# The last 64-token sample tile folded onto 128 partitions for the final expert sum, second layer norm and output

A Trainium2 kernel in raw Bass, reviewed for correctness before it was run.

## The reference

~~~python
import jax, jax.numpy as jnp
from jax import lax
import numpy as np
D_MODEL = 1024
BATCH = 1
SEQ = 256
DEPTH = 1
DEC_BATCH = 8
DEC_SEQ = 8
PAST_LEN = 2048
PAGE_SIZE = 128
LRU_WIDTH = D_MODEL
LRU_HEADS = 16
LRU_BLOCK = LRU_WIDTH // LRU_HEADS
LRU_C = 8.0
CONV_A_WIDTH = 4
SC_WIDTH = D_MODEL
CONV_B_WIDTH = 3
IN_WIDTH = 2 * LRU_WIDTH + 3 * SC_WIDTH + 2 * D_MODEL
N_EXPERTS = 32
TOP_K = 4
D_FF = D_MODEL
SWIGLU_LIMIT = 7.0
SWIGLU_ALPHA = 1.702
MOE_BLOCK = 128
LN_EPS = 1e-5
DEEPNORM_ALPHA = (2.0 * DEPTH) ** 0.25
DEEPNORM_BETA = (8.0 * DEPTH) ** -0.25
kernel_name = "hawk_shortconv_moe_deepnorm_step"
def layernorm(x, g, b):
    xf = x.astype(jnp.float32)
    mu = jnp.mean(xf, axis=-1, keepdims=True)
    var = jnp.mean(jnp.square(xf - mu), axis=-1, keepdims=True)
    y = (xf - mu) * lax.rsqrt(var + LN_EPS) * g.astype(jnp.float32) + b.astype(jnp.float32)
    return y.astype(x.dtype)
def causal_dwconv(x, buf, w):
    width = w.shape[0]
    s = x.shape[1]
    xp = jnp.concatenate([buf.astype(x.dtype), x], axis=1)
    y = xp[:, 0:s] * w[0]
    for k in range(1, width):
        y = y + xp[:, k:k + s] * w[k]
    return y, xp[:, -(width - 1):]
def rglru(x, wa, ba, wx, bx, lam, h0):
    bsz, s, _ = x.shape
    xb = x.reshape(bsz, s, LRU_HEADS, LRU_BLOCK)
    r = jax.nn.sigmoid((jnp.einsum("bshi,hij->bshj", xb, wa).reshape(bsz, s, LRU_WIDTH) + ba).astype(jnp.float32))
    i = jax.nn.sigmoid((jnp.einsum("bshi,hij->bshj", xb, wx).reshape(bsz, s, LRU_WIDTH) + bx).astype(jnp.float32))
    log_a = -LRU_C * r * jax.nn.softplus(-lam.astype(jnp.float32))
    a = jnp.exp(log_a)
    b = jnp.sqrt(-jnp.expm1(2.0 * log_a)) * (i * x.astype(jnp.float32))
    b = b.at[:, 0].add(a[:, 0] * h0.astype(jnp.float32))
    def combine(left, right):
        a_l, b_l = left
        a_r, b_r = right
        return a_l * a_r, a_r * b_l + b_r
    _, h = lax.associative_scan(combine, (a, b), axis=1)
    return h.astype(x.dtype), h[:, -1].astype(x.dtype)
def moe_ffn(x, router_w, router_b, w_gu, b_gu, w_down, b_down):
    bsz, s, d = x.shape
    t = bsz * s
    x2 = x.reshape(t, d)
    logits = x2.astype(jnp.float32) @ router_w.astype(jnp.float32) + router_b.astype(jnp.float32)
    top_vals, top_idx = lax.top_k(logits, TOP_K)
    gates = jax.nn.softmax(top_vals, axis=-1).astype(x.dtype)
    n_assign = t * TOP_K
    flat_e = top_idx.reshape(n_assign).astype(jnp.int32)
    flat_tok = jnp.repeat(jnp.arange(t, dtype=jnp.int32), TOP_K)
    flat_w = gates.reshape(n_assign)
    order = jnp.argsort(flat_e)
    sorted_e = flat_e[order]
    counts = jnp.zeros((N_EXPERTS,), jnp.int32).at[flat_e].add(1)
    padded = (counts + MOE_BLOCK - 1) // MOE_BLOCK * MOE_BLOCK
    start = jnp.cumsum(counts) - counts
    end_pad = jnp.cumsum(padded)
    start_pad = end_pad - padded
    dest = start_pad[sorted_e] + jnp.arange(n_assign, dtype=jnp.int32) - start[sorted_e]
    n_blocks = -(-n_assign // MOE_BLOCK) + N_EXPERTS
    n_rows = n_blocks * MOE_BLOCK
    row_tok = jnp.full((n_rows,), t, jnp.int32).at[dest].set(flat_tok[order])
    row_w = jnp.zeros((n_rows,), x.dtype).at[dest].set(flat_w[order])
    block_e = jnp.minimum(
        jnp.searchsorted(end_pad, jnp.arange(n_blocks, dtype=jnp.int32) * MOE_BLOCK, side="right"),
        N_EXPERTS - 1)
    x_rows = jnp.concatenate([x2, jnp.zeros((1, d), x.dtype)], axis=0)[row_tok]
    x_rows = x_rows.reshape(n_blocks, MOE_BLOCK, d)
    def expert_block(args):
        xb, e = args
        gu = xb @ w_gu[e] + b_gu[e]
        gate = jnp.minimum(gu[:, :D_FF], SWIGLU_LIMIT)
        up = jnp.clip(gu[:, D_FF:], -SWIGLU_LIMIT, SWIGLU_LIMIT)
        h = (up + 1.0) * (gate * jax.nn.sigmoid(SWIGLU_ALPHA * gate))
        return h @ w_down[e] + b_down[e]
    y_rows = lax.map(expert_block, (x_rows, block_e)).reshape(n_rows, d)
    y = jax.ops.segment_sum(y_rows * row_w[:, None], row_tok, num_segments=t + 1)[:t]
    return y.reshape(bsz, s, d)
def hybrid_layer(x, h0, conv_a_buf, sc_buf, w_in, b_in, conv_a_w, conv_a_b, lru_wa, lru_ba, lru_wx, lru_bx,
                 lru_lambda, conv_b_w, w_out, ln1_g, ln1_b, router_w, router_b, w_gu, b_gu, w_down, b_down,
                 ln2_g, ln2_b):
    proj = x @ w_in + b_in
    splits = [LRU_WIDTH, 2 * LRU_WIDTH, 2 * LRU_WIDTH + SC_WIDTH, 2 * LRU_WIDTH + 2 * SC_WIDTH,
              2 * LRU_WIDTH + 3 * SC_WIDTH, 2 * LRU_WIDTH + 3 * SC_WIDTH + D_MODEL]
    xa, ga, b_gate, c_gate, v_sc, m_a, m_b = jnp.split(proj, splits, axis=-1)
    xa_c, conv_a_new = causal_dwconv(xa, conv_a_buf, conv_a_w)
    h, h_last = rglru(xa_c + conv_a_b, lru_wa, lru_ba, lru_wx, lru_bx, lru_lambda, h0)
    y_a = h * jax.nn.gelu(ga)
    u_c, sc_new = causal_dwconv(c_gate * v_sc, sc_buf, conv_b_w)
    y_b = b_gate * u_c
    mixed = (jax.nn.sigmoid(m_a) * y_a + jax.nn.sigmoid(m_b) * y_b) @ w_out
    x = layernorm(DEEPNORM_ALPHA * x + mixed, ln1_g, ln1_b)
    x = layernorm(DEEPNORM_ALPHA * x + moe_ffn(x, router_w, router_b, w_gu, b_gu, w_down, b_down), ln2_g, ln2_b)
    return x, h_last, conv_a_new, sc_new
def setup_inputs(seed: int = 0) -> dict:
    key = jax.random.key(seed)
    ks = jax.random.split(key, 26)
    nrm = lambda k, shape, scale: scale * jax.random.normal(k, shape, jnp.float32)
    u = jax.random.uniform(ks[9], (DEPTH, LRU_WIDTH), jnp.float32, 0.9, 0.999)
    a0 = u ** (1.0 / LRU_C)
    lru_lambda = jnp.log(a0) - jnp.log1p(-a0)
    return {
        "x_prompt": nrm(ks[0], (BATCH, SEQ, D_MODEL), 1.0),
        "x_sample": nrm(ks[1], (DEC_BATCH, DEC_SEQ, D_MODEL), 1.0),
        "state_rglru_h": nrm(ks[2], (DEPTH, DEC_BATCH, LRU_WIDTH), 0.5),
        "state_rglru_conv": nrm(ks[3], (DEPTH, DEC_BATCH, CONV_A_WIDTH - 1, LRU_WIDTH), 1.0),
        "state_shortconv": nrm(ks[4], (DEPTH, DEC_BATCH, CONV_B_WIDTH - 1, SC_WIDTH), 1.0),
        "w_in": nrm(ks[5], (DEPTH, D_MODEL, IN_WIDTH), D_MODEL ** -0.5),
        "b_in": nrm(ks[6], (DEPTH, IN_WIDTH), 0.02),
        "conv_a_w": nrm(ks[7], (DEPTH, CONV_A_WIDTH, LRU_WIDTH), CONV_A_WIDTH ** -0.5),
        "conv_a_b": nrm(ks[8], (DEPTH, LRU_WIDTH), 0.02),
        "lru_wa": nrm(ks[10], (DEPTH, LRU_HEADS, LRU_BLOCK, LRU_BLOCK), LRU_BLOCK ** -0.5),
        "lru_ba": nrm(ks[11], (DEPTH, LRU_WIDTH), 0.02),
        "lru_wx": nrm(ks[12], (DEPTH, LRU_HEADS, LRU_BLOCK, LRU_BLOCK), LRU_BLOCK ** -0.5),
        "lru_bx": nrm(ks[13], (DEPTH, LRU_WIDTH), 0.02),
        "lru_lambda": lru_lambda,
        "conv_b_w": nrm(ks[14], (DEPTH, CONV_B_WIDTH, SC_WIDTH), CONV_B_WIDTH ** -0.5),
        "w_out": nrm(ks[15], (DEPTH, D_MODEL, D_MODEL), DEEPNORM_BETA * D_MODEL ** -0.5),
        "ln1_g": 1.0 + nrm(ks[16], (DEPTH, D_MODEL), 0.02),
        "ln1_b": nrm(ks[17], (DEPTH, D_MODEL), 0.02),
        "router_w": nrm(ks[18], (DEPTH, D_MODEL, N_EXPERTS), D_MODEL ** -0.5),
        "router_b": nrm(ks[19], (DEPTH, N_EXPERTS), 0.01),
        "w_gu": nrm(ks[20], (DEPTH, N_EXPERTS, D_MODEL, 2 * D_FF), D_MODEL ** -0.5),
        "b_gu": nrm(ks[21], (DEPTH, N_EXPERTS, 2 * D_FF), 0.02),
        "w_down": nrm(ks[22], (DEPTH, N_EXPERTS, D_FF, D_MODEL), DEEPNORM_BETA * D_FF ** -0.5),
        "b_down": nrm(ks[23], (DEPTH, N_EXPERTS, D_MODEL), 0.02),
        "ln2_g": 1.0 + nrm(ks[24], (DEPTH, D_MODEL), 0.02),
        "ln2_b": nrm(ks[25], (DEPTH, D_MODEL), 0.02),
    }
def reference(x_prompt, x_sample, state_rglru_h, state_rglru_conv, state_shortconv, w_in, b_in, conv_a_w,
              conv_a_b, lru_wa, lru_ba, lru_wx, lru_bx, lru_lambda, conv_b_w, w_out, ln1_g, ln1_b, router_w,
              router_b, w_gu, b_gu, w_down, b_down, ln2_g, ln2_b):
    xp, xs = x_prompt, x_sample
    bp = x_prompt.shape[0]
    hp_l, cp_l, sp_l, hs_l, cs_l, ss_l = [], [], [], [], [], []
    for l in range(DEPTH):
        params = (w_in[l], b_in[l], conv_a_w[l], conv_a_b[l], lru_wa[l], lru_ba[l], lru_wx[l], lru_bx[l],
                  lru_lambda[l], conv_b_w[l], w_out[l], ln1_g[l], ln1_b[l], router_w[l], router_b[l],
                  w_gu[l], b_gu[l], w_down[l], b_down[l], ln2_g[l], ln2_b[l])
        h0 = jnp.zeros((bp, LRU_WIDTH), xp.dtype)
        ca0 = jnp.zeros((bp, CONV_A_WIDTH - 1, LRU_WIDTH), xp.dtype)
        cb0 = jnp.zeros((bp, CONV_B_WIDTH - 1, SC_WIDTH), xp.dtype)
        xp, hp, cp, sp = hybrid_layer(xp, h0, ca0, cb0, *params)
        xs, hs, cs, ss = hybrid_layer(xs, state_rglru_h[l], state_rglru_conv[l], state_shortconv[l], *params)
        hp_l.append(hp); cp_l.append(cp); sp_l.append(sp)
        hs_l.append(hs); cs_l.append(cs); ss_l.append(ss)
    return (xp, xs, jnp.stack(hp_l), jnp.stack(cp_l), jnp.stack(sp_l), jnp.stack(hs_l), jnp.stack(cs_l),
            jnp.stack(ss_l))
_drawn_inputs = setup_inputs
def setup_inputs(seed=0):
    import zlib
    import numpy as np
    out = dict(_drawn_inputs(seed))
    spreads = {}
    factors = {'lru_ba': 8.0,
     'lru_bx': 7.129,
     'router_b': 3.084,
     'b_gu': 8.0,
     'b_down': 6.379,
     'ln2_g': 2.85,
     'ln2_b': 2.807}
    for name, (base, spread) in spreads.items():
        noise = np.random.default_rng([zlib.crc32(name.encode()), seed]).standard_normal(out[name].shape)
        drawn = base * np.exp(spread * noise) if base else spread * noise
        out[name] = __import__('jax').numpy.asarray(drawn.astype(out[name].dtype))
    for name, factor in factors.items():
        out[name] = (out[name] * factor).astype(out[name].dtype)
    return out
~~~

## The kernel before

This version passed the check below.

Parts that the change does not touch are left out, as marked.

~~~python
from contextlib import ExitStack
import concourse.bass as bass
from concourse import mybir
P = 128
D = 1024
KC = D // P
SEQ, DB, DS = 256, 8, 8
NS = DB * DS
T = SEQ + NS
TILES = [(0, P), (P, P), (2 * P, NS)]
IN_W = 7 * D
NP = 7 * KC
RING = 4
SLOTS, UNITS = 11, 6
HALVED = (0, 1, 2, 4, 10)
SLOT_OF = (2, 0, 1, 4, 3, 5, 6, 7, 8, 9, 10)
FREED, SPLIT = SLOTS, SLOTS + 4
WIDE = 4 * D
LOOP = 14
ALONE = (0, LOOP, LOOP + 2)
AHEAD, FIRST_X = 3, 3
NE, TOPK, FF = 32, 4, 1024
ROWS = 64
MAX_EXTRA = T * TOPK // ROWS
NB = (T + ROWS - 1) // ROWS
HALF = 512
ALPHA = 2.0 ** 0.25
EPS = 1e-5
LIMIT, SW_ALPHA = 7.0, 1.702
XA, GA, BG, CG, V, MA, MB = range(7)
ORDER = [XA, CG, V, GA, BG, MA, MB]
CAW, CAB, LBA, LBX, LAM, CBW, BIN = 0, 32, 40, 48, 56, 64, 88
NPRM = BIN + 7 * KC
ALU = mybir.AluOpType
ACT = mybir.ActivationFunctionType
AX_X = mybir.AxisListType.X
# ... lines 37 to 41 left out
XB, TB, CB = 2, 3, (4, 6, 4)
LAST_SUMS = ((1, 6), (0, 4), (2, 2))
T_ORDER = (2, 0, 1)
XT_BANK = {2: 5, 0: 0, 1: 2}
LG_BANK = {2: 4, 0: 5, 1: 0}
EARLY = {4: 2, 5: 3, 6: 0, 7: 1}
PREV, LIST = LOOP - 1, 24
LOWEST, HIGHEST = -3.0e38, 3.0e38
# ... lines 50 to 56 left out
def hybrid_layer(nc, x_prompt, x_sample, state_h, state_conv, state_sc, w_in, b_in, conv_a_w,
# ... lines 58 to 62 left out
    with ctx:
        def sb(name, shape, dt=F32):
            return ctx.enter_context(nc.sbuf_tensor(name, shape, dt))
        def sem(name):
            return ctx.enter_context(nc.semaphore(name))
        base = -(-nc.sbuf_base // 32) * 32
        size = (nc.sbuf_usable_end - base) // 32 * 32
        ctx.enter_context(nc.sbuf_tensor("arena", [P, size // 4], F32))
        slot = 4 * WIDE
        XT, X1 = SLOTS * slot, SLOTS * slot + 12 * D
        MID = X1 + 12 * D
        MID_SIZE = 10 * D
# ... lines 75 to 141 left out
        PS = ctx.enter_context(nc.psum_tensor("PS", [P, 8, HALF], F32))
        tiles = place("tiles", [P, 12 * T + 2 * P], 5 * slot)
        bgt, cgt, vt, gel, tma, tmb, xc, tr, ti, rr, aa, sq = (tiles[:, i * T:(i + 1) * T] for i in range(12))
        wcur = tiles[:, 12 * T:12 * T + 2 * P].rearrange("p (a n) -> p a n", a=2)
        hh = rr
        uc = cgt
        xa_p, xa_s = xa_pad[:, 0:259], xa_pad[:, 259:347].rearrange("p (b s) -> p b s", b=DB)
        cv_p, cv_s = cv_pad[:, 0:258], cv_pad[:, 258:338].rearrange("p (b s) -> p b s", b=DB)
        def halves(ap):
            return ap.rearrange("p (a n) -> p a n", a=2)
        def pr(t):
            return t[:, 0:SEQ]
        def sm(t):
            return t[:, SEQ:T].rearrange("p (b s) -> p b s", b=DB)
        mid = place("mid", [P, MID_SIZE // 4], MID)
        xg_sb, xgT_f = (mid[:, i * HALF:(i + 1) * HALF] for i in range(2))
        ys = place("ys", [P, 2, HALF], MID + 8 * HALF, F32R)
        ys_last = place("ys_last", [P, 2, HALF], (2 * SLOT_OF[UNITS * NE % SLOTS] + 1) * 2 * WIDE + 4 * D, F32R)
        def y_rows(a, low, to=ys):
            first = ROWS * (a ^ low)
            return to[first:first + ROWS, a, :]
        th = mid[:, 4 * HALF:5 * HALF]
        hT_f = th
        xgT = xgT_f.rearrange("p (j a r) -> p j a r", j=4, a=2)
        hT = hT_f.rearrange("p (j a r) -> p j a r", j=4, a=2)
        th_last = xg_sb
        hT_last = th_last.rearrange("p (j a r) -> p j a r", j=4, a=2)
        gm, up = PS[:, 0, :], PS[:, 1, :]
        pos4 = mid[:, 5 * HALF - 3 * P:5 * HALF].rearrange("p (t a h e) -> p t a h e", t=3, a=2, h=2)
        rat = [0]
        def route(n):
            rat[0] += n
            assert rat[0] <= D
            return x_tok[:, 2, rat[0] - n:rat[0]]
# ... lines 176 to 216 left out
        top_ok, exp_ok = sem("top_ok"), sem("exp_ok")
        mask_ok, rank_done, gate_ok = sem("mask_ok"), sem("rank_done"), sem("gate_ok")
        consts_r, cnt_done, pad_ok = sem("consts_r"), sem("cnt_done"), sem("pad_ok")
        pos_ok, pos_turned, posT_ok = sem("pos_ok"), sem("pos_turned"), sem("posT_ok")
        tab_ok, tab_done, items_ok = sem("tab_ok"), sem("tab_done"), sem("items_ok")
        oh_ok, oh_first = sem("oh_ok"), sem("oh_first")
        xg_half, tx_half, xgT_half = sem("xg_half"), sem("tx_half"), sem("xgT_half")
        xg_done, xg_ok, tx_done, xgT_ok = (sem(n) for n in ("xg_done", "xg_ok", "tx_done", "xgT_ok"))
        spread_done, ohT_ok = sem("spread_done"), sem("ohT_ok")
        used = sem("used")
        gm_ok, th_ok, h_ok, ht_done, hT_ok, yhi_ok, ylo_ok = (
            sem(n) for n in ("gm_ok", "th_ok", "h_ok", "ht_done", "hT_ok", "yhi_ok", "ylo_ok"))
        c_done, c_taken = sem("c_done"), sem("c_taken")
        rg_done, rg_ok = sem("rg_done"), sem("rg_ok")
        out_ok, out_sem, so_out = sem("out_ok"), sem("out_sem"), sem("so_out")
        sum_ok, mean_ok, square_ok, spread2_ok, root_ok = (
            sem(n) for n in ("sum_ok", "mean_ok", "square_ok", "spread2_ok", "root_ok"))
        dve_own, dve_end = sem("dve_own"), sem("dve_end")
        block = ctx.enter_context(nc.Block())
        win_v = w_in[0].rearrange("(k p) n -> p k n", p=P)
        wout_v = w_out[0].rearrange("(k p) n -> p k n", p=P)
        def out_rows(j):
            return ring[:, (4, 7, 16, 17)[j], :].rearrange("p (k n) -> p k n", k=2)
        HALF_K = KC // 2
        out_hi = place("out_hi", [P, HALF_K, D], 10 * slot, F32R)
        out_lo = place("out_lo", [P, HALF_K, D], slot, F32R)
        out2_hi = place("out2_hi", [P, HALF_K, D], 9 * slot, F32R)
        out2_lo = place("out2_lo", [P, HALF_K, D], 8 * slot, F32R)
        def half_of(n, h):
            if n == 0:
                return ring[:, 5 + h, :]
            if n == 4 and h == 0:
                return x_tok[:, 0:2, :].rearrange("p a n -> p (a n)")
            return ring[:, 2 * SLOT_OF[n % SLOTS] + h, :]
        def rows_at(n):
            return [half_of(n, k // 2)[:, k % 2 * D:(k % 2 + 1) * D] for k in range(4)]
        mix_s = place("mix_s", [P, 2, 2, HALF_K, P], X1, F32R)
        mix2_hi = place("mix2_hi", [P, 2, HALF_K, P], 7 * slot + 8 * D, F32R)
        mix2_lo = place("mix2_lo", [P, KC, T], MID, F32R)
        def mix_of(t, ks=slice(0, HALF_K)):
            return mixT[:, ks, t * P:(t + 1) * P]
        ln2g, ln2b = half_of(UNITS * NE, 0)[:, 0:D], half_of(UNITS * NE, 0)[:, D:2 * D]
# ... lines 259 to 272 left out
        def _(sp):
# ... lines 274 to 285 left out
            def load_unit(n, e=None):
                k, src = rows_of_unit(n, e)
                h = 2 * SLOT_OF[n % SLOTS]
                sp.dma_start(ring[:, h:h + 2, :].rearrange("p h (j n) -> p (h j) n", j=k // 2), src)\
                  .then_inc(unit_in[n % SLOTS], 16)
            def load_half(n, j):
                k, src = rows_of_unit(n, None)
# ... lines 293 to 299 left out
            for src, n in ((conv_a_w, 32), (conv_a_b, 8), (lru_ba, 8), (lru_bx, 8), (lru_lambda, 8), (conv_b_w, 24)):
                v = src[0] if n > 8 else src
                sp.dma_start(vrows[rows:rows + n, 0, :], v.rearrange("a (c p) -> (a c) p", p=P)).then_inc(prm_in, 16)
                rows += n
            sp.dma_start(vrows[0:7 * KC, 1, :], b_in.rearrange("a (c p) -> (a c) p", p=P)).then_inc(prm_in, 16)
# ... lines 305 to 314 left out
            def load_bias(a):
                for h in range(2):
# ... lines 317 to 319 left out
                    sp.dma_start(bias_raw[rows, 2 * HALF:3 * HALF],
                                 b_down[0, :, a * HALF:(a + 1) * HALF]).then_inc(bias_in, 16)
            def load_out(j):
                sp.dma_start(out_rows(j), wout_v[:, 2 * j:2 * j + 2, :]).then_inc(wout_in[j], 16)
# ... lines 324 to 336 left out
            sp.dma_start(rw[:, :, :], router_w[0].rearrange("(k p) e -> p k e", p=P)).then_inc(misc_in, 16)
            sp.dma_start(rb[:, 0:NE], router_b[0:1, :].to_broadcast([P, NE])).then_inc(misc_in, 16)
            sp.dma_start(ln_g, ln1_g[0:1, :].to_broadcast([P, D])).then_inc(ln_in, 16)
            for j in range(2, 4):
                sp.wait_ge(lo_ok, NP - 6 + 2 * j)
                load_out(j)
            sp.wait_ge(proj_done, NP)
            sp.dma_start(ln_b, ln1_b[0:1, :].to_broadcast([P, D])).then_inc(ln_in, 16)
            load_unit(6)
            load_unit(3)
# ... lines 347 to 364 left out
            for n in range(SLOTS, UNITS * (LOOP + 2)):
                sp.wait_ge(used, n - SLOTS + 1)
                if n == FREED:
                    load_half(n, 1).then_inc(unit_in[0], 16)
# ... lines 369 to 376 left out
            with sp.If(n_loop > 1):
                with sp.Fori(1, n_loop) as it:
                    for s in range(2):
                        e = sp.value_load(items[0:1, 0, ds(2 * it + (s + 1), 1)], min_val=0, max_val=NE - 1)
                        for u in range(UNITS):
                            j = UNITS * s + u
                            before = (j - SLOTS if j >= SLOTS else
                                      j - 2 * UNITS if j >= 2 * UNITS - SLOTS else j + SLOTS - 2 * UNITS)
                            sp.wait_ge(used, it * (2 * UNITS) + (UNITS * LOOP + before + 1))
                            load_unit(UNITS * LOOP + j, e)
            for n in range(UNITS * (LOOP + 2), UNITS * NE - 2):
                sp.wait_ge(used, n_more * (2 * UNITS) + (n - SLOTS + 1))
                load_unit(n)
            for n in range(UNITS * NE - 2, UNITS * NE):
                sp.wait_ge(used, n_more * (2 * UNITS) + (n - SLOTS + 1))
                for h in range(2):
                    load_half(n, h).then_inc(last_in[n % 2 * 2 + h], 16)
            sp.wait_ge(used, n_more * (2 * UNITS) + (UNITS * NE - SLOTS + 1))
            sp.dma_start(ln2g, ln2_g[0:1, :].to_broadcast([P, D])).then_inc(ln2_in, 16)
            sp.dma_start(ln2b, ln2_b[0:1, :].to_broadcast([P, D])).then_inc(ln2_in, 16)
            for q, (t, _) in enumerate(LAST_SUMS):
                t0, n = TILES[t]
                sp.wait_ge(out_ok, q + 1)
                dst = y_prompt[0, t0:t0 + n, :] if t < 2 else y_sample.rearrange("b s d -> (b s) d")
                sp.dma_start(dst, x1[0:n, t, :]).then_inc(out_sem, 16)
            sp.wait_ge(out_sem, 48)
        @block.gpsimd
        def _(pool):
            pool.memset(ident[:, :], 0.0).then_inc(pool_own, 1)
            pool.memset(upper[:, :], 1.0).then_inc(pool_own, 1)
            pool.memset(ones[:, :], 1.0).then_inc(const_ok, 1)
            pool.wait_ge(pool_own, 2)
            pool.affine_select(out=ident[:, :], in_=ident[:, :], compare_op=ALU.not_equal, fill=1.0,
                               base=0, pattern=[[-1, P]], channel_multiplier=1).then_inc(const_ok, 1)
            pool.affine_select(out=upper[:, :], in_=upper[:, :], compare_op=ALU.is_gt, fill=0.0,
                               base=0, pattern=[[1, P]], channel_multiplier=-1).then_inc(const_ok, 1)
            pool.memset(wab, 0.0).then_inc(zero_ok, 1)
            pool.memset(rb[:, NE:], 0.0).then_inc(pad_ok, 1)
            pool.iota(iota, pattern=[[1, ROWS]], base=1, channel_multiplier=0,
                      allow_small_or_imprecise_dtypes=True).then_inc(const_ok, 1)
            pool.iota(row_no[:, :], pattern=[[0, 1]], base=0, channel_multiplier=1,
                      allow_small_or_imprecise_dtypes=True).then_inc(const_ok, 1)
        @block.scalar
        def _(act):
            def split_high(q):
                act.wait_ge(raw_in[q % RING], 16 * (q // RING + 1))
                if q >= RING:
                    act.wait_ge(proj_done, q - RING + 1)
                act.activation(w_hi[:, q % RING], raw[:, q % RING], ACT.Copy).then_inc(hi_ok, 1)
            act.dma_start(x_tok[0:NS, 2, :], x_sample.rearrange("b s d -> (b s) d")).then_inc(x_in[2], 16)
            for k in range(KC):
                if k == FIRST_X:
                    split_high(0)
                act.wait_ge(x_turned, k + 1)
                act.activation(x_hi[:, k, :], PS[:, k, 0:T], ACT.Copy).then_inc(proj_taken, 1)
            for q in range(1, AHEAD):
                split_high(q)
            act.wait_ge(prm_turned, 1)
            act.activation(prm, PS[:, 6, 0:NPRM], ACT.Copy).then_inc(gates_taken, 1)
            act.wait_ge(st_turned, 1)
            act.activation(stT, PS[:, 7, 0:KC * 48].rearrange("p (k r) -> p k r", k=KC), ACT.Copy)\
               .then_inc(gates_taken, 1)
            split_high(AHEAD)
            act.wait_ge(prm_ok, 1)
            act.activation(spt[:, 0, :], spt[:, 1, :], ACT.Exp, scale=-1.0).then_inc(prm_ok, 1)
            for q in range(NP):
                c, j = q // 7, q % 7
# ... lines 444 to 453 left out
                if j == 3 and c in EARLY:
                    k = EARLY[c]
                    act.wait_ge(wout_in[k // 2], 16)
                    act.activation(out_hi[:, k, :], out_rows(k // 2)[:, k % 2, :], ACT.Copy).then_inc(outhi_ok, 1)
                if j == 4 and c == KC - 1:
                    act.wait_ge(wcur_ok, KC)
                    act.wait_ge(block_ok, HALF_K + 1)
                    for t in range(2):
                        act.activation(mix_s[:, t, 0], mix_of(t), ACT.Copy).then_inc(mixhi_ok, 1)
                act.wait_ge(proj_done, q + 1)
                ps = PS[:, j % 6, 0:T]
                if m == XA:
                    act.wait_ge(xa_free, c + 1)
                    act.activation(xa_p[:, 3:259], pr(ps), ACT.Identity, bias=bias)
                    act.activation(xa_s[:, :, 3:11], sm(ps), ACT.Identity, bias=bias).then_inc(proj_taken, 1)
                elif m in (CG, V, BG):
                    if m == CG and c > 0:
                        act.wait_ge(merged_ok, c)
                    act.activation({CG: cgt, V: vt, BG: bgt}[m], ps, ACT.Identity, bias=bias).then_inc(proj_taken, 1)
                elif m == GA:
                    act.activation(gel, ps, ACT.Gelu_apprx_tanh, bias=bias).then_inc(proj_taken, 1)
                else:
                    dst, o = (tma, c) if m == MA else (tmb, KC + c)
                    if m == MA:
                        act.wait_ge(block_ok, c + 1)
                    act.activation(dst, ps, ACT.Tanh, bias=bhalf[:, o:o + 1], scale=0.5).then_inc(proj_taken, 1)
                if j == 6:
                    act.wait_ge(gates_done, 2 * c + 2)
# ... lines 482 to 485 left out
                    act.wait_ge(gates_taken, 2 * c + 4)
                    act.activation(tr, tr, ACT.Tanh, bias=sp2[:, c:c + 1], scale=sp2[:, c:c + 1]).then_inc(t_ok, 1)
                    act.wait_ge(t_ok, c + 1)
                    act.activation(sq, tr, ACT.Sqrt).then_inc(sq_ok, 1)
            def turned(q):
# ... lines 491 to 495 left out
                else:
                    src = PS[:, b, :].rearrange("p (k m) -> p k m", m=n)
                act.activation(xT[:, :, t0:t0 + n], src, ACT.Copy).then_inc(x1T_ok, 1)
            for k in range(HALF_K):
                act.wait_ge(wout_in[2 + k // 2], 16)
                act.activation(out2_hi[:, k, :], out_rows(2 + k // 2)[:, k % 2, :], ACT.Copy).then_inc(out2hi_ok, 1)
            act.wait_ge(block_ok, KC + 1)
            for t in range(2):
                act.activation(mix2_hi[:, t], mix_of(t, slice(HALF_K, KC)), ACT.Copy).then_inc(mix2hi_ok, 1)
            act.wait_ge(wout_done, 1)
            act.activation(x1[0:NS, 2, HALF:D], PS[64:64 + NS, 4, :], ACT.Copy).then_inc(shifted, 1)
            for q, t in enumerate(T_ORDER):
                n = TILES[t][1]
                act.wait_ge(var_ok, q + 1)
                act.activation(mv[0:n, t, 3:4], mv[0:n, t, 2:3], ACT.Sqrt).then_inc(std_ok, 1)
                if q == 1:
                    turned(0)
# ... lines 513 to 524 left out
            def take_xg(count):
                act.wait_ge(xg_done, count)
                act.activation(xg_sb, PS[:, XB, :], ACT.Copy).then_inc(xg_ok, 1)
            def take_xgT(count):
                act.wait_ge(tx_done, count)
                act.activation(xgT_f, PS[:, TB, :], ACT.Copy).then_inc(xgT_ok, 1)
            act.wait_ge(xg_done, 1)
            act.activation(xg_sb[:, 0:2 * P], PS[:, XB, 0:2 * P], ACT.Copy).then_inc(xg_half, 1)
            act.activation(xg_sb[:, 2 * P:], PS[:, XB, 2 * P:], ACT.Copy).then_inc(xg_ok, 1)
            act.wait_ge(tx_half, 1)
            act.activation(xgT_f[:, 0:2 * P], PS[:, TB, 0:2 * P], ACT.Copy).then_inc(xgT_half, 1)
            act.wait_ge(tx_done, 1)
            act.activation(xgT_f[:, 2 * P:], PS[:, 7, 2 * P:], ACT.Copy).then_inc(xgT_ok, 1)
            act.wait_ge(pos_turned, 1)
            act.activation(posT4[:, :], PS[:, 6, 0:T], ACT.Copy).then_inc(posT_ok, 1)
            act.wait_ge(so_ok, 1)
            row = 0
            for dst, n in ((h_prompt[0], 1), (h_sample[0], 8), (conv_prompt[0, 0], 3),
                           (conv_sample[0].rearrange("b j d -> (b j) d"), 24), (sc_prompt[0, 0], 2),
                           (sc_sample[0].rearrange("b j d -> (b j) d"), 16)):
                act.dma_start(dst, so_rows[row:row + n, :]).then_inc(so_out, 16)
                row += n
            def one_expert(i, it):
                act.wait_ge(gm_ok, 2 * it + (i + 1))
                act.activation(th, gm, ACT.Tanh, scale=SW_ALPHA / 2).then_inc(th_ok, 1)
                if i + 1 < NE:
                    take_xg(2 * it + (rows_in(i) + 1))
                act.wait_ge(ht_done, 2 * it + (i + 1))
                act.activation(hT_f, PS[:, TB, :], ACT.Copy, scale=0.5).then_inc(hT_ok, 1)
                if i + 1 < NE:
                    take_xgT(2 * it + (rows_in(i) + 1))
                act.wait_ge(used, 2 * UNITS * it + UNITS * (i + 1))
                for a in range(2):
                    act.activation(y_rows(a, 0), PS[64 * a:64 * a + 64, XB, :], ACT.Copy).then_inc(yhi_ok, 1)
            for i in range(LOOP):
                one_expert(i, 0)
            act.wait_ge(items_ok, 1)
            n_loop = act.value_load(pairs[0:1, 0:1], min_val=1, max_val=1 + MAX_EXTRA // 2)
            n_more = act.value_load(pairs[0:1, 1:2], min_val=0, max_val=MAX_EXTRA // 2)
            with act.Fori(0, n_loop) as it:
                for i in range(LOOP, LOOP + 2):
                    one_expert(i, it)
            take_xg(2 * n_more + rows_in(LOOP + 2))
            take_xgT(2 * n_more + rows_in(LOOP + 2))
            for i in range(LOOP + 2, NE - 2):
                one_expert(i, n_more)
            i, twice = NE - 1, 2 * n_more
            act.wait_ge(gm_ok, twice + i)
            act.activation(th, gm, ACT.Tanh, scale=SW_ALPHA / 2).then_inc(th_ok, 1)
            take_xg(twice + rows_in(i))
            act.wait_ge(ht_done, twice + i)
            act.activation(hT_f, PS[:, TB, :], ACT.Copy, scale=0.5).then_inc(hT_ok, 1)
            take_xgT(twice + rows_in(i))
            act.wait_ge(gm_ok, twice + (i + 1))
            act.activation(th_last, gm, ACT.Tanh, scale=SW_ALPHA / 2).then_inc(th_ok, 1)
            act.wait_ge(ht_done, twice + (i + 1))
            act.activation(th_last, PS[:, TB, :], ACT.Copy, scale=0.5).then_inc(hT_ok, 1)
            act.wait_ge(rg_ok, 2)
            for s, (missing, bank) in enumerate(((2, XB), (0, 1))):
                act.wait_ge(used, 2 * UNITS * n_more + (UNITS * NE - missing))
                for a in range(2):
                    rows = slice(64 * a, 64 * a + 64)
                    act.activation(y_rows(a, 0, (ys, ys_last)[s]), PS[rows, bank, :], ACT.Copy, scale=row_gate[rows, s, s:s + 1])\
                       .then_inc(yhi_ok, 1)
            for q, (t, _) in enumerate(LAST_SUMS):
                n = TILES[t][1]
                act.wait_ge(sum_ok, q + 1)
                act.activation(mean[0:n, t:t + 1], total[0:n, t:t + 1], ACT.Copy, scale=-1.0 / D).then_inc(mean_ok, 1)
                act.wait_ge(mean_ok, q + 1)
                act.activation(squares[0:n, :], y_acc[0:n, t, :], ACT.Square, bias=mean[0:n, t:t + 1],
                               accum_out=square[0:n, t:t + 1]).then_inc(square_ok, 1)
            act.wait_ge(spread2_ok, 1)
            act.activation(root, spread, ACT.Sqrt).then_inc(root_ok, 1)
            act.wait_ge(so_out, 96)
        @block.tensor
        def _(pe):
            mm = pe.matmul
            def keep_warm(n, bank):
                for _ in range(n):
                    mm(PS[:, bank, :], ones_r[:, :], bias4[:, 0, :], start=True, stop=True)
            def keep_busy(n, bank):
                for _ in range(n):
                    mm(PS[:, bank, 0:P], ones[:, :], ones[:, :], start=True, stop=True)
            pe.wait_ge(const_ok, 1)
            keep_busy(12, 7)
            pe.wait_ge(const_ok, 5)
            def turn_tokens(t, k):
                t0, n = TILES[t]
                return pe.transpose(PS[:, k, t0:t0 + n], x_tok[0:n, t, k * P:(k + 1) * P], ident[0:n, 0:n])
# ... lines 614 to 631 left out
            for q in range(NP):
# ... lines 633 to 645 left out
                if j == 6:
# ... lines 647 to 649 left out
                    for a in range(2):
                        mm(PS[:, 6 + a, 0:T], wcur[:, a, :], xc, start=True, stop=True).then_inc(gates_done, 1)
            pe.wait_ge(proj_taken, KC + 7 * KC)
            def project(k):
# ... lines 654 to 686 left out
            for a in range(2):
                project_split(0, a, True).then_inc(wout_done, 1)
            for ks in (range(2), range(2, HALF_K)):
                for a in range(2):
# ... lines 691 to 796 left out
            def one_expert(i, it):
# ... lines 798 to 852 left out
                if i > 0:
                    pe.wait_ge(c_taken, 6 * it + (3 * i + 1))
                    sum_up(0)
                add_down_bias(s, XB)
                pe.wait_ge(hT_ok, 2 * it + (i + 1))
                for u in range(2):
# ... lines 859 to 861 left out
                    for j in range(4):
                        for a in range(2):
                            last = mm(PS[64 * a:64 * a + 64, XB, :], hT[:, j, u, :],
                                      w[j][:, a * HALF:(a + 1) * HALF],
                                      start=False, stop=(u == 1 and j == 3))
                    last.then_inc(used, 1)
            for i in range(LOOP):
                one_expert(i, 0)
# ... lines 870 to 881 left out
            def gate_up(n):
                for u in range(4):
                    w = unit(n + u, n_more)
                    for j in range(2):
                        for b in range(2):
                            for a in range(2):
                                last = mm(PS[64 * a:64 * a + 64, b, :], xgT[:, 2 * (u % 2) + j, u // 2, :],
                                          w[2 * j + b][:, a * HALF:(a + 1) * HALF],
                                          start=False, stop=(u == 3 and j == 1))
                    last.then_inc(used, 1)
            def spread(s):
                mm(PS[:, TB, 0:T], chosen(s), posT4[:, :], start=True, stop=True).then_inc(spread_done, 1)
            def down(w, h, u, rows, bank):
                for j in rows:
                    for a in range(2):
# ... lines 897 to 906 left out
            gather_gates()
            pe.wait_ge(c_taken, 6 * n_more + 3 * (i - 1))
            pe.wait_ge(ohT_ok, twice + (i - 1))
            combine(2, 1, CB[2])
# ... lines 911 to 918 left out
            turn_x(xg_sb, tx_done)
            pe.wait_ge(c_taken, 6 * n_more + (3 * (i - 1) + 1))
            combine(0, 1, CB[0])
            pe.wait_ge(xgT_ok, twice + rows_in(i))
            gate_up(n + 4)
            spread(1)
            add_down_bias(0, XB)
            down(unit(n + 8, n_more), hT, 0, range(4), XB).then_inc(used, 1)
            pe.wait_ge(ohT_ok, twice + (i + 1))
            pe.wait_ge(h_ok, twice + (i + 1))
            turn_h(th_last, ht_done)
            down(unit(n + 9, n_more), hT, 1, range(4), XB).then_inc(used, 1)
            add_down_bias(1, 1)
            pe.wait_ge(hT_ok, twice + (i + 1))
            for u in range(2):
                w = rows_at(n + 10 + u)
                for half in range(2):
                    pe.wait_ge(last_in[2 * u + half], 16)
                    last = down(w, hT_last, u, (2 * half, 2 * half + 1), 1)
                last.then_inc(used, 1)
            def last_sums(s, a):
                for t, bank in LAST_SUMS:
                    t0, n = TILES[t]
                    last = mm(PS[0:n, bank + a, :], onehotT[:, s, t0:t0 + n], (ys, ys_last)[s][:, a, :],
                              start=(s == 0), stop=(s == 1))
                    if s == 1 and a == 1:
                        last.then_inc(c_done, 1)
            pe.wait_ge(ylo_ok, twice + i)
            pe.wait_ge(c_taken, 6 * n_more + 3 * i)
            last_sums(0, 0)
            last_sums(0, 1)
            for a in range(2):
                pe.wait_ge(ylo_ok, 2 * n_more + (NE + a))
                last_sums(1, a)
        @block.vector
        def _(dve):
            link = Chain(dve, dve_own)
            dve.memset(xa_p[:, 0:3], 0.0).then_inc(xa_free, 1)
            link(dve.memset(cv_p[:, 0:2], 0.0))
            def split_low(q):
                dve.wait_ge(hi_ok, q + 1)
                dve.tensor_tensor(w_lo[:, q % RING], raw[:, q % RING], w_hi[:, q % RING].bitcast(F32),
                                  ALU.subtract).then_inc(lo_ok, 1)
            dve.wait_ge(const_ok, 3)
            dve.tensor_copy(upper_r[:, :], upper[:, :])
            dve.tensor_copy(ones_r[:, :], ones[:, :]).then_inc(consts_r, 1)
            for k in range(KC):
                if k == FIRST_X:
                    split_low(0)
                dve.wait_ge(proj_taken, k + 1)
# ... lines 969 to 994 left out
            def par(col, c):
                return prm[:, ds(c + col, 1)]
            def stt(out, in0, scalar, in1, op0, op1):
                return dve.scalar_tensor_tensor(out=out, in0=in0, scalar=scalar, in1=in1, op0=op0, op1=op1)
            def bias_low(c, a):
# ... lines 1000 to 1004 left out
            def out_low(c, h):
                k, cols = EARLY[c], slice(h * HALF, (h + 1) * HALF)
                dve.wait_ge(outhi_ok, c - 3)
                dve.tensor_tensor(out_lo[:, k, cols], out_rows(k // 2)[:, k % 2, cols],
                                  out_hi[:, k, cols].bitcast(F32), ALU.subtract).then_inc(outlo_ok, 1)
            def constants():
                dve.memset(items[0:1, :, :], 0.0).then_inc(zero_ok, 1)
# ... lines 1012 to 1247 left out
            def take_row_gates(s):
                dve.wait_ge(rg_done, s + 1)
                dve.tensor_copy(row_gate[:, s, :], PS[:, TB, T:T + 2]).then_inc(rg_ok, 1)
            def scaled_low(s, count, bank, to):
                for a in range(2):
                    rows = slice(64 * a, 64 * a + 64)
# ... lines 1254 to 1258 left out
            def one_expert(i, it, before, row, following):
# ... lines 1260 to 1262 left out
                if i + 1 < NE:
                    dve.wait_ge(xg_done, 2 * it + rows_in(i))
                    pick(1 - s, *following)
                dve.wait_ge(used, 2 * UNITS * it + (UNITS * i + 4))
                dve.tensor_scalar(gm, gm, LIMIT, None, ALU.min).then_inc(gm_ok, 1)
                link(dve.tensor_scalar(up, up, LIMIT, -LIMIT, ALU.min, ALU.max))
                if i > 0:
                    dve.wait_ge(spread_done, 2 * it + (i + 1))
                    dve.tensor_scalar(onehotT[:, s, :], PS[:, TB, 0:T], row, None, ALU.is_equal).then_inc(ohT_ok, 1)
                dve.wait_ge(th_ok, 2 * it + (i + 1))
                link(stt(th, th, 1.0, gm, ALU.add, ALU.mult))
                stt(th, up, 1.0, th, ALU.add, ALU.mult).then_inc(h_ok, 1)
                if i == NE - 3:
                    take_row_gates(0)
                if i == 0:
                    dve.wait_ge(spread_done, 1)
                    dve.tensor_scalar(onehotT[:, s, :], PS[:, CB[1], 0:T], row, None, ALU.is_equal).then_inc(ohT_ok, 1)
                    dve.wait_ge(gate_ok, 1)
                    dve.wait_ge(items_ok, 1)
                    dve.wait_ge(used, 5)
                for q, t in enumerate((2, 1, 0)):
                    count = 6 * it + (3 * i + q + 1)
                    last = begin(t) if i == 0 else add(t, before, count, CB[t])
                    last.then_inc(c_taken, 1)
            for i in range(LOOP):
                one_expert(i, 0, i - 1, row_at[:, 0:1], (i + 1,))
# ... lines 1289 to 1306 left out
            def activate(s, units, count, h):
                dve.wait_ge(used, 2 * UNITS * n_more + units)
                dve.tensor_scalar(gm, gm, LIMIT, None, ALU.min).then_inc(gm_ok, 1)
                link(dve.tensor_scalar(up, up, LIMIT, -LIMIT, ALU.min, ALU.max))
                dve.wait_ge(spread_done, count)
                dve.tensor_scalar(onehotT[:, s, :], PS[:, TB, 0:T], row_at[:, 0:1], None, ALU.is_equal)\
                   .then_inc(ohT_ok, 1)
                dve.wait_ge(th_ok, count)
                link(stt(h, h, 1.0, gm, ALU.add, ALU.mult))
                stt(h, up, 1.0, h, ALU.add, ALU.mult).then_inc(h_ok, 1)
            i, twice = NE - 1, 2 * n_more
            low_part(twice + (i - 1))
            dve.wait_ge(xg_done, twice + rows_in(i - 1))
            pick(1, i)
            activate(0, UNITS * (i - 1) + 4, twice + i, th)
            take_row_gates(1)
            for q, t in enumerate((2, 1, 0)):
                add(t, i - 2, 6 * n_more + (3 * (i - 1) + q + 1), CB[t]).then_inc(c_taken, 1)
            activate(1, UNITS * (i - 1) + 8, twice + (i + 1), th_last)
            scaled_low(0, twice + i, XB, ys)
            scaled_low(1, twice + NE, 1, ys_last)
            dve.memset(mv[NS:P, 2, :], 1.0)
            for q, (t, bank) in enumerate(LAST_SUMS):
                n = TILES[t][1]
                dve.wait_ge(c_done, 6 * n_more + (3 * (NE - 2) + q + 1))
                y = halves(y_acc[0:n, t, :])
                dve.scalar_tensor_tensor(out=y, in0=PS[0:n, bank:bank + 2, :], scalar=1.0, in1=y,
                                         op0=ALU.mult, op1=ALU.add, accum_out=total[0:n, t:t + 1]).then_inc(sum_ok, 1)
            dve.wait_ge(ln2_in, 32)
            for q, (t, _) in enumerate(LAST_SUMS):
                n = TILES[t][1]
                if q == 2:
                    dve.wait_ge(square_ok, 3)
                    dve.tensor_scalar(spread, square, 1.0 / D, EPS, ALU.mult, ALU.add).then_inc(spread2_ok, 1)
                dve.wait_ge(mean_ok, q + 1)
                last = stt(x1[0:n, t, :], y_acc[0:n, t, :], mean[0:n, t:t + 1], ln2g[0:n, :], ALU.add, ALU.mult)
            link = Chain(dve, dve_end)
            dve.wait_ge(root_ok, 1)
            link(dve.reciprocal(inverse, root))
            link(dve.tensor_tensor(newton, inverse, inverse, ALU.mult))
            link(dve.tensor_tensor(newton, newton, spread, ALU.mult))
            link(dve.tensor_scalar(newton, newton, -0.5, 1.5, ALU.mult, ALU.add))
            link(dve.tensor_tensor(inverse, inverse, newton, ALU.mult))
            for q, (t, _) in enumerate(LAST_SUMS):
                n = TILES[t][1]
                stt(x1[0:n, t, :], x1[0:n, t, :], inverse[0:n, t:t + 1], ln2b[0:n, :], ALU.mult, ALU.add)\
                    .then_inc(out_ok, 1)
_INS = ["x_prompt", "x_sample", "state_rglru_h", "state_rglru_conv", "state_shortconv", "w_in", "b_in", "conv_a_w",
        "conv_a_b", "lru_wa", "lru_ba", "lru_wx", "lru_bx", "lru_lambda", "conv_b_w", "w_out", "ln1_g", "ln1_b",
        "router_w", "router_b", "w_gu", "b_gu", "w_down", "b_down", "ln2_g", "ln2_b"]
_OUTS = [(1, SEQ, D), (DB, DS, D), (1, 1, D), (1, 1, 3, D), (1, 1, 2, D), (1, DB, D), (1, DB, 3, D), (1, DB, 2, D)]
def kernel(**inputs):
    import numpy as _np
    import concourse.bacc as _bacc
    from concourse import mybir as _mybir
    from concourse.bass_utils import run_bass_kernel_spmd as _run
    nc = _bacc.Bacc("TRN2", target_bir_lowering=False, num_devices=1, dynamic_dma_scratch_size=64)
    arrays, args = {}, []
    for name in _INS:
        a = _np.ascontiguousarray(inputs[name])
        arrays[f"in_{name}"] = a
        args.append(nc.dram_tensor(f"in_{name}", a.shape, _mybir.dt.from_np(a.dtype), kind="ExternalInput").ap())
    for i, shape in enumerate(_OUTS):
        args.append(nc.dram_tensor(f"out_{i}", shape, _mybir.dt.float32, kind="ExternalOutput").ap())
# ... lines 1371 to 1374 left out
~~~

## The change

The tail treats the 64 sample tokens as a 128 by 512 tile: columns 0–511 on partitions 0–63 and columns 512–1023 on partitions 64–127. This roughly halves the elements per partition in the final accumulate, square and normalise steps. Zero-padded one-hot operands send each column half to its own partitions of one PSUM bank, and a 0/1 `fold` matrix adds the two halves' sums and squares. Buffers go into a ring slot that has become free, the running sum is moved there by two early DMAs, and the sample store is split over two queues.

~~~diff
--- before.py
+++ after.py
@@ -156,8 +156,15 @@
         mid = place("mid", [P, MID_SIZE // 4], MID)
         xg_sb, xgT_f = (mid[:, i * HALF:(i + 1) * HALF] for i in range(2))
         ys = place("ys", [P, 2, HALF], MID + 8 * HALF, F32R)
         ys_last = place("ys_last", [P, 2, HALF], (2 * SLOT_OF[UNITS * NE % SLOTS] + 1) * 2 * WIDE + 4 * D, F32R)
+        free_slot = SLOT_OF[(UNITS * NE + 1) % SLOTS] * slot
+        onehot_f = place("onehot_f", [P, 2, 3 * NS], free_slot, F32R)
+        fold = place("fold", [P, P], free_slot + 4 * 6 * NS)
+        y_f = place("y_f", [P, HALF], free_slot + 2 * D)[:, :]
+        x_f = place("x_f", [P, HALF], free_slot + 4 * D)[:, :]
+        ln2g_f = place("ln2g_f", [P, HALF], free_slot + 6 * D)[:, :]
+        ln2b_f = place("ln2b_f", [P, HALF], free_slot + 8 * D)[:, :]
         def y_rows(a, low, to=ys):
             first = ROWS * (a ^ low)
             return to[first:first + ROWS, a, :]
         th = mid[:, 4 * HALF:5 * HALF]
@@ -228,14 +235,17 @@
             sem(n) for n in ("gm_ok", "th_ok", "h_ok", "ht_done", "hT_ok", "yhi_ok", "ylo_ok"))
         c_done, c_taken = sem("c_done"), sem("c_taken")
         rg_done, rg_ok = sem("rg_done"), sem("rg_ok")
         out_ok, out_sem, so_out = sem("out_ok"), sem("out_sem"), sem("so_out")
+        y_f_in, onehot_f_ok, folded = sem("y_f_in"), sem("onehot_f_ok"), sem("folded")
         sum_ok, mean_ok, square_ok, spread2_ok, root_ok = (
             sem(n) for n in ("sum_ok", "mean_ok", "square_ok", "spread2_ok", "root_ok"))
         dve_own, dve_end = sem("dve_own"), sem("dve_end")
         block = ctx.enter_context(nc.Block())
         win_v = w_in[0].rearrange("(k p) n -> p k n", p=P)
         wout_v = w_out[0].rearrange("(k p) n -> p k n", p=P)
+        def sample_half(a):
+            return y_sample.rearrange("b s d -> (b s) d")[:, a * HALF:(a + 1) * HALF]
         def out_rows(j):
             return ring[:, (4, 7, 16, 17)[j], :].rearrange("p (k n) -> p k n", k=2)
         HALF_K = KC // 2
         out_hi = place("out_hi", [P, HALF_K, D], 10 * slot, F32R)
@@ -393,14 +403,21 @@
                     load_half(n, h).then_inc(last_in[n % 2 * 2 + h], 16)
             sp.wait_ge(used, n_more * (2 * UNITS) + (UNITS * NE - SLOTS + 1))
             sp.dma_start(ln2g, ln2_g[0:1, :].to_broadcast([P, D])).then_inc(ln2_in, 16)
             sp.dma_start(ln2b, ln2_b[0:1, :].to_broadcast([P, D])).then_inc(ln2_in, 16)
+            sp.wait_ge(used, n_more * (2 * UNITS) + (UNITS * NE - SLOTS + 2))
+            for a in range(2):
+                rows, cols = slice(64 * a, 64 * a + 64), slice(a * HALF, (a + 1) * HALF)
+                sp.dma_start(ln2g_f[rows, :], ln2_g[0:1, cols].to_broadcast([64, HALF])).then_inc(ln2_in, 16)
+                sp.dma_start(ln2b_f[rows, :], ln2_b[0:1, cols].to_broadcast([64, HALF])).then_inc(ln2_in, 16)
             for q, (t, _) in enumerate(LAST_SUMS):
                 t0, n = TILES[t]
                 sp.wait_ge(out_ok, q + 1)
-                dst = y_prompt[0, t0:t0 + n, :] if t < 2 else y_sample.rearrange("b s d -> (b s) d")
-                sp.dma_start(dst, x1[0:n, t, :]).then_inc(out_sem, 16)
-            sp.wait_ge(out_sem, 48)
+                if t < 2:
+                    sp.dma_start(y_prompt[0, t0:t0 + n, :], x1[0:n, t, :]).then_inc(out_sem, 16)
+                else:
+                    sp.dma_start(sample_half(0), x_f[0:64, :]).then_inc(out_sem, 16)
+            sp.wait_ge(out_sem, 64)
         @block.gpsimd
         def _(pool):
             pool.memset(ident[:, :], 0.0).then_inc(pool_own, 1)
             pool.memset(upper[:, :], 1.0).then_inc(pool_own, 1)
@@ -574,8 +591,11 @@
             take_xg(twice + rows_in(i))
             act.wait_ge(ht_done, twice + i)
             act.activation(hT_f, PS[:, TB, :], ACT.Copy, scale=0.5).then_inc(hT_ok, 1)
             take_xgT(twice + rows_in(i))
+            act.wait_ge(c_taken, 6 * n_more + (3 * (i - 1) + 1))
+            for a in range(2):
+                act.dma_start(y_f[64 * a:64 * a + 64, :], y_acc[0:NS, 2, a * HALF:(a + 1) * HALF]).then_inc(y_f_in, 16)
             act.wait_ge(gm_ok, twice + (i + 1))
             act.activation(th_last, gm, ACT.Tanh, scale=SW_ALPHA / 2).then_inc(th_ok, 1)
             act.wait_ge(ht_done, twice + (i + 1))
             act.activation(th_last, PS[:, TB, :], ACT.Copy, scale=0.5).then_inc(hT_ok, 1)
@@ -586,16 +606,22 @@
                     rows = slice(64 * a, 64 * a + 64)
                     act.activation(y_rows(a, 0, (ys, ys_last)[s]), PS[rows, bank, :], ACT.Copy, scale=row_gate[rows, s, s:s + 1])\
                        .then_inc(yhi_ok, 1)
             for q, (t, _) in enumerate(LAST_SUMS):
-                n = TILES[t][1]
-                act.wait_ge(sum_ok, q + 1)
-                act.activation(mean[0:n, t:t + 1], total[0:n, t:t + 1], ACT.Copy, scale=-1.0 / D).then_inc(mean_ok, 1)
+                if t < 2:
+                    act.wait_ge(sum_ok, q + 1)
+                    sums, y = total[:, t:t + 1], y_acc[:, t, :]
+                else:
+                    act.wait_ge(folded, 1)
+                    sums, y = PS[:, 3, 0:1], y_f
+                act.activation(mean[:, t:t + 1], sums, ACT.Copy, scale=-1.0 / D).then_inc(mean_ok, 1)
                 act.wait_ge(mean_ok, q + 1)
-                act.activation(squares[0:n, :], y_acc[0:n, t, :], ACT.Square, bias=mean[0:n, t:t + 1],
-                               accum_out=square[0:n, t:t + 1]).then_inc(square_ok, 1)
+                act.activation(squares[:, 0:D if t < 2 else HALF], y, ACT.Square, bias=mean[:, t:t + 1],
+                               accum_out=square[:, t:t + 1]).then_inc(square_ok, 1)
             act.wait_ge(spread2_ok, 1)
             act.activation(root, spread, ACT.Sqrt).then_inc(root_ok, 1)
+            act.wait_ge(out_ok, 3)
+            act.dma_start(sample_half(1), x_f[64:128, :]).then_inc(out_sem, 16)
             act.wait_ge(so_out, 96)
         @block.tensor
         def _(pe):
             mm = pe.matmul
@@ -938,19 +964,28 @@
                 last.then_inc(used, 1)
             def last_sums(s, a):
                 for t, bank in LAST_SUMS:
                     t0, n = TILES[t]
-                    last = mm(PS[0:n, bank + a, :], onehotT[:, s, t0:t0 + n], (ys, ys_last)[s][:, a, :],
-                              start=(s == 0), stop=(s == 1))
+                    y = (ys, ys_last)[s][:, a, :]
+                    if t < 2:
+                        last = mm(PS[:, bank + a, :], onehotT[:, s, t0:t0 + n], y, start=(s == 0), stop=(s == 1))
+                    else:
+                        last = mm(PS[:, bank, :], onehot_f[:, s, NS * (1 - a):NS * (3 - a)], y,
+                                  start=(s == 0 and a == 0), stop=(s == 1 and a == 1))
                     if s == 1 and a == 1:
                         last.then_inc(c_done, 1)
             pe.wait_ge(ylo_ok, twice + i)
             pe.wait_ge(c_taken, 6 * n_more + 3 * i)
+            pe.wait_ge(onehot_f_ok, 1)
             last_sums(0, 0)
             last_sums(0, 1)
             for a in range(2):
                 pe.wait_ge(ylo_ok, 2 * n_more + (NE + a))
                 last_sums(1, a)
+            pe.wait_ge(sum_ok, 3)
+            mm(PS[:, 3, 0:2], fold[:, :], mv[:, 2, 0:2], start=True, stop=True).then_inc(folded, 1)
+            pe.wait_ge(square_ok, 3)
+            mm(PS[:, 3, 8:10], fold[:, :], mv[:, 2, 2:4], start=True, stop=True).then_inc(folded, 1)
         @block.vector
         def _(dve):
             link = Chain(dve, dve_own)
             dve.memset(xa_p[:, 0:3], 0.0).then_inc(xa_free, 1)
@@ -1322,36 +1357,45 @@
             take_row_gates(1)
             for q, t in enumerate((2, 1, 0)):
                 add(t, i - 2, 6 * n_more + (3 * (i - 1) + q + 1), CB[t]).then_inc(c_taken, 1)
             activate(1, UNITS * (i - 1) + 8, twice + (i + 1), th_last)
+            dve.memset(onehot_f[:, :, 0:NS].bitcast(F32), 0.0)
+            dve.memset(onehot_f[:, :, 2 * NS:3 * NS].bitcast(F32), 0.0)
+            for h in range(2):
+                dve.tensor_tensor(fold[:, 64 * h:64 * h + 64], ident[:, 0:64], ident[:, 64:128], ALU.add)
+            dve.tensor_copy(onehot_f[:, :, NS:2 * NS], onehotT[:, :, 2 * P:T].bitcast(F32)).then_inc(onehot_f_ok, 1)
             scaled_low(0, twice + i, XB, ys)
             scaled_low(1, twice + NE, 1, ys_last)
-            dve.memset(mv[NS:P, 2, :], 1.0)
             for q, (t, bank) in enumerate(LAST_SUMS):
-                n = TILES[t][1]
                 dve.wait_ge(c_done, 6 * n_more + (3 * (NE - 2) + q + 1))
-                y = halves(y_acc[0:n, t, :])
-                dve.scalar_tensor_tensor(out=y, in0=PS[0:n, bank:bank + 2, :], scalar=1.0, in1=y,
-                                         op0=ALU.mult, op1=ALU.add, accum_out=total[0:n, t:t + 1]).then_inc(sum_ok, 1)
-            dve.wait_ge(ln2_in, 32)
+                if t < 2:
+                    y, added = halves(y_acc[:, t, :]), PS[:, bank:bank + 2, :]
+                else:
+                    dve.wait_ge(y_f_in, 32)
+                    y, added = y_f, PS[:, bank, :]
+                dve.scalar_tensor_tensor(out=y, in0=added, scalar=1.0, in1=y,
+                                         op0=ALU.mult, op1=ALU.add, accum_out=total[:, t:t + 1]).then_inc(sum_ok, 1)
+            dve.wait_ge(ln2_in, 96)
             for q, (t, _) in enumerate(LAST_SUMS):
-                n = TILES[t][1]
                 if q == 2:
-                    dve.wait_ge(square_ok, 3)
-                    dve.tensor_scalar(spread, square, 1.0 / D, EPS, ALU.mult, ALU.add).then_inc(spread2_ok, 1)
+                    dve.wait_ge(square_ok, 2)
+                    dve.tensor_scalar(spread[:, 0:2], square[:, 0:2], 1.0 / D, EPS, ALU.mult, ALU.add)
+                    dve.wait_ge(folded, 2)
+                    dve.tensor_scalar(spread[:, 2:3], PS[:, 3, 8:9], 1.0 / D, EPS, ALU.mult, ALU.add)\
+                       .then_inc(spread2_ok, 1)
                 dve.wait_ge(mean_ok, q + 1)
-                last = stt(x1[0:n, t, :], y_acc[0:n, t, :], mean[0:n, t:t + 1], ln2g[0:n, :], ALU.add, ALU.mult)
+                x, y, g = (x1[:, t, :], y_acc[:, t, :], ln2g) if t < 2 else (x_f, y_f, ln2g_f)
+                last = stt(x, y, mean[:, t:t + 1], g, ALU.add, ALU.mult)
             link = Chain(dve, dve_end)
             dve.wait_ge(root_ok, 1)
             link(dve.reciprocal(inverse, root))
             link(dve.tensor_tensor(newton, inverse, inverse, ALU.mult))
             link(dve.tensor_tensor(newton, newton, spread, ALU.mult))
             link(dve.tensor_scalar(newton, newton, -0.5, 1.5, ALU.mult, ALU.add))
             link(dve.tensor_tensor(inverse, inverse, newton, ALU.mult))
             for q, (t, _) in enumerate(LAST_SUMS):
-                n = TILES[t][1]
-                stt(x1[0:n, t, :], x1[0:n, t, :], inverse[0:n, t:t + 1], ln2b[0:n, :], ALU.mult, ALU.add)\
-                    .then_inc(out_ok, 1)
+                x, b = (x1[:, t, :], ln2b) if t < 2 else (x_f, ln2b_f)
+                stt(x, x, inverse[:, t:t + 1], b, ALU.mult, ALU.add).then_inc(out_ok, 1)
 _INS = ["x_prompt", "x_sample", "state_rglru_h", "state_rglru_conv", "state_shortconv", "w_in", "b_in", "conv_a_w",
         "conv_a_b", "lru_wa", "lru_ba", "lru_wx", "lru_bx", "lru_lambda", "conv_b_w", "w_out", "ln1_g", "ln1_b",
         "router_w", "router_b", "w_gu", "b_gu", "w_down", "b_down", "ln2_g", "ln2_b"]
 _OUTS = [(1, SEQ, D), (DB, DS, D), (1, 1, D), (1, 1, 3, D), (1, 1, 2, D), (1, DB, D), (1, DB, 3, D), (1, DB, 2, D)]
~~~

## The check

The check is the build for the chip, then a run in the instruction-level simulator with its race detector on. The run must end, and the outputs must be finite and agree with the reference within bounds. The ways it can end:

A. it passes
B. a data race: two accesses to the same memory (SBUF, PSUM or DRAM) that nothing orders, a PSUM bank conflict among them
C. a semaphore race: a wait that different increments can meet, or an increment or clear that is not ordered with a wait and can change what the wait sees
D. deadlock or hang: instructions wait on each other for ever, whether the build finds the cycle, the simulator stops, or the run times out
E. NaN or inf turns up in an output or on the way
F. wrong values: finite, but they differ from the reference by more than the check allows
G. a read of memory that was never written or still holds another tile's data, or an access out of bounds
H. the build refuses the kernel: no space, an operand or instruction that the hardware rules do not allow, or a check of the builder such as low-precision accumulation
I. the chip stops the program with an error

## The review, before the run

**Reused slot.** `(UNITS * NE + 1) % SLOTS` is 193 % 11 = 6, and `SLOT_OF[6]` is 6. The slot's last occupant is unit 182; unit 193 is never loaded.
- The SP DMAs wait for `UNITS * NE - SLOTS + 2` = 183 uses, so unit 182 has been consumed.
- The ACT copies into `y_f` wait for `c_taken`. DVE raises it after `activate(0, ...)`, which waited for 184 uses.
- DVE's own writes come after the wait for 188 uses.
- Offsets are 0–1536 `onehot_f`, 1536–2048 `fold`, then four 2048-byte buffers ending at 10240 of 16384. Nothing overlaps.
- `ln2g`, `ln2b` and `ys_last` lie in slot 5. The placement of `squares` is not shown.

**Running sum.** `c_taken` reaches 3·30 + 1 when `add(2, ...)` has finished `y_acc[:, 2]`, and nothing writes that part afterwards. Both DMAs count 16, and DVE waits `y_f_in` 32 before its in-place add.

ACT's new wait comes before `th_last`. What it awaits needs only earlier ACT work, and PE passes `combine(2, 1, CB[2])` without needing `th_last`. There is no cycle.

**Padded matmul.** For a = 0 the operand is columns 64:192, one-hot then zeros; for a = 1 it is 0:128, zeros then one-hot. Bank 2 gets four matmuls, with start only on the first and stop only on the last. All write 128 partitions, so the one start covers every quadrant, and no later start clears the bits of a partial sum (the Trainium skill's PSUM page describes that bank-wide clear). Earlier readers of bank 2 finish before `ylo_ok`, as in the old version. `onehot_f_ok` sits on the last DVE write, so it also covers the memsets and `fold`.

**Bank 3.** It no longer carries sample sums. Its last readers, the `onehotT` compare, the row gates and the `th_last` copy, precede PE's waits. The first fold waits `sum_ok` 3. ACT reads column 0 before raising `square_ok` 3, which the second fold waits for. DVE reads column 8 after `folded` 2.

**Counts.** `ln2_in` is 2 + 4 DMAs = 96. `out_sem` is three SP stores plus one ACT store = 64. `mean_ok`, `square_ok` and `out_ok` each reach 3. DVE's `square_ok` 2 and `folded` 2 need no later DVE work.

**DVE hazards.** The copy of `onehotT[:, 1]` follows a `link` wait inside `activate(1)`. `y_f` is read after `mean_ok` 3, which depends on its write. The `spread[:, 0:2]` write precedes the instruction that raises `spread2_ok` on the same engine.

**Numerics.** `fold[k, m]` is 1 where k and m agree modulo 64, so both halves receive the full 1024-column sum and square. Dividing by D remains right.

**Doubtful: the extra fold columns.** `mv[:, 2, 0:2]` and `mv[:, 2, 2:4]` each feed two columns, and only the first result is read. The neighbours look like `mean` and `spread`, written for this tile only after the corresponding fold. The deleted `dve.memset(mv[NS:P, 2, :], 1.0)` used to define rows 64–127, and the visible first-norm write covers only `mv[0:n, ...]`. If those bytes were never written, a NaN lands in PSUM columns 1 and 9. It cannot reach columns 0 or 8, but a check on intermediates could object. `mv`'s placement is in omitted lines, so no shown line closes this. It is the place that deserves the least trust.

**Doubtful: operand dtype.** `onehot_f` is F32R, yet its zero pads are memset through `.bitcast(F32)`. Zero is exact, so values are safe. Elsewhere the visible F32R constants come from copies with F32R output, for instance `dve.tensor_copy(ones_r[:, :], ones[:, :])`, so a builder rule on producers would reject these memsets. No such rule is shown.

Ordering, counts and arithmetic hold; the two doubts rest on lines not shown.

Chances: A 0.45, B 0.04, C 0.01, D 0.03, E 0.18, F 0.04, G 0.10, H 0.14, I 0.01.

Forecast: A

## The result

The version read memory that it had not written, or went out of bounds.

~~~text
RuntimeError: Attempt to read data for sbuf tensor mv_84 (id: 42) accessed memory that's partially uninitialized
~~~

## The repair

A later version passed the same check. Against the failing version:

~~~diff
--- before.py
+++ after.py
@@ -1354,21 +1354,23 @@
             dve.wait_ge(xg_done, twice + rows_in(i - 1))
             pick(1, i)
             activate(0, UNITS * (i - 1) + 4, twice + i, th)
             take_row_gates(1)
             for q, t in enumerate((2, 1, 0)):
                 add(t, i - 2, 6 * n_more + (3 * (i - 1) + q + 1), CB[t]).then_inc(c_taken, 1)
             activate(1, UNITS * (i - 1) + 8, twice + (i + 1), th_last)
             dve.memset(onehot_f[:, :, 0:NS].bitcast(F32), 0.0)
             dve.memset(onehot_f[:, :, 2 * NS:3 * NS].bitcast(F32), 0.0)
+            dve.memset(mv[NS:P, 2, :], 1.0)
             for h in range(2):
                 dve.tensor_tensor(fold[:, 64 * h:64 * h + 64], ident[:, 0:64], ident[:, 64:128], ALU.add)
             dve.tensor_copy(onehot_f[:, :, NS:2 * NS], onehotT[:, :, 2 * P:T].bitcast(F32)).then_inc(onehot_f_ok, 1)
+            dve.wait_ge(onehot_f_ok, 1)
             scaled_low(0, twice + i, XB, ys)
             scaled_low(1, twice + NE, 1, ys_last)
             for q, (t, bank) in enumerate(LAST_SUMS):
                 dve.wait_ge(c_done, 6 * n_more + (3 * (NE - 2) + q + 1))
                 if t < 2:
                     y, added = halves(y_acc[:, t, :]), PS[:, bank:bank + 2, :]
                 else:
                     dve.wait_ge(y_f_in, 32)
                     y, added = y_f, PS[:, bank, :]
~~~

## Which parts matter

Each of these was run through the same check:

- only the part of the repair at lines 1363 to 1363 (from `for h in range(2):`) of the failing version: passed the check
- only the part of the repair at lines 1366 to 1366 (from `scaled_low(0, twice + i, XB, ys)`) of the failing version: read memory that it had not written, or went out of bounds, as before

## Why

**The cause.** Two things in the change meet. It deletes `dve.memset(mv[NS:P, 2, :], 1.0)`, and it adds two matmuls that read `mv[:, 2, ...]` on all 128 partitions, two columns at a time:

`mm(PS[:, 3, 0:2], fold[:, :], mv[:, 2, 0:2], start=True, stop=True)`
`mm(PS[:, 3, 8:10], fold[:, :], mv[:, 2, 2:4], start=True, stop=True)`

Only the first column of each result is used: `PS[:, 3, 0:1]` for the mean and `PS[:, 3, 8:9]` for the spread. This use implies that columns 0 and 2 of `mv[:, 2, :]` are `total` and `square` for tile 2. The new code writes both on all 128 partitions, through `accum_out=total[:, t:t + 1]` and `accum_out=square[:, t:t + 1]`. Columns 1 and 3 are only companions in the operand.

**Why the companions are unwritten.** Tile 2 holds 64 tokens, and the visible first-norm write for a tile is `mv[0:n, t, 3:4]`, which covers rows 0–63 here. The deleted memset was what defined rows 64–127 in every column. The version before needed it because it ran `dve.tensor_scalar(spread, square, ...)` over all 128 rows while tile 2's squares filled only `0:n`.

The other writers of this tile's statistics come too late to help. ACT writes `mean[:, 2:3]` after `act.wait_ge(folded, 1)`. DVE writes `spread[:, 2:3]` after `dve.wait_ge(folded, 2)`. If these are columns 1 and 3, the shown code fills rows 64–127 of each only after the matmul that reads them.

**How the message comes about.** PE passes `pe.wait_ge(sum_ok, 3)`, so column 0 is complete. It then reads `mv[:, 2, 0:2]`. Of those 256 elements, the 64 in column 1 on partitions 64–127 have no shown writer so far. That matches "accessed memory that's partially uninitialized" for `mv_84`. The message names no instruction. The first fold is the earliest such read in code order, and the second has the same defect in column 3.

**The repair.** It restores `dve.memset(mv[NS:P, 2, :], 1.0)` and puts it before the `tensor_copy` that raises `onehot_f_ok`. PE waits for that semaphore and for `sum_ok` 3 before the folds, so the rows are defined when they are read. The memset precedes the accumulate that puts the real sums into column 0. ACT's accumulate fills column 2 before the second fold.

The runs of parts decide between the two lines. The memset alone passed. The added `dve.wait_ge(onehot_f_ok, 1)` alone failed as before, so it has nothing to do with this failure. It makes later DVE work wait for the memset and the copy; the check did not need that.

The memset removes the undefined read itself. The value 1.0 does not matter, because the products of columns 1 and 3 are never read.

**Not settled.** The lines that place `mv` and name its columns are left out, so the mapping is inferred. Whether a one-column moving operand would also do is not run.

## On a chip

The outputs should not suffer: the Trainium skill's page on TensorE gives a matmul as `lhsT.T @ rhs`, so leftover bytes in columns 1 and 3 reach only PSUM columns 1 and 9, and the code reads only columns 0 and 8. On that reading only the checker objects, though no chip run is shown.

## The review in hindsight

The review found the fault and then forecast A. Under "Doubtful: the extra fold columns" it named the deleted memset, rows 64–127, and the late writes of the neighbouring columns.

The step that went wrong is "If those bytes were never written, a NaN lands in PSUM columns 1 and 9. It cannot reach columns 0 or 8, but a check on intermediates could object." It followed the value to the outputs and put 0.18 on E, against 0.10 on G. The read itself is what stops the run, whether or not its result is used.

It then said "no shown line closes this" and still forecast a pass at 0.45. The placement of `mv` was indeed left out, but printed code spoke for the fault. The earlier passing version carried `dve.memset(mv[NS:P, 2, :], 1.0)` ahead of a 128-row read of `square`, of which tile 2 had written only `0:n`. A deliberate initialiser there is good evidence that nothing else defined those rows, and the new folds read columns 1 and 3 before any visible write to them on those rows.

Its second doubt, the F32R memsets through `.bitcast(F32)`, was unfounded: the repair keeps them and passed.

## What to carry to other kernels

When a change deletes a memset, list every element it defined and find, for each one that is still read, a new writer that is ordered before that read. Do this per column and per partition, above all when a partial tile is widened to 128 partitions. A matmul operand widened by a companion column is a read of that column too, and the check can stop on it even if the result is never used. An unclosed suspicion about an unwritten read should count towards the read failing, not only towards bad values reaching an output.
